# A change to a kernel

A Trainium2 kernel in raw Bass. Each change is traced through the code before it is run; then its result is given, and at the end why.

## The inputs

From the reference program:

~~~python
D_MODEL = 1024
BATCH = 1
SEQ = 512
DEPTH = 2
HEAD_DIM = 64
N_HEADS_A = 8
N_HEADS_B = 8
WIDTH_A = N_HEADS_A * HEAD_DIM
WIDTH_B = N_HEADS_B * HEAD_DIM
DILATED_CONFIGS = ((128, 1), (512, 4), (2048, 16))
SEG = 128
Q_BLOCK = 128
RET_HEADS = 4
RET_QK_DIM = D_MODEL // RET_HEADS
RET_V_DIM = 2 * D_MODEL // RET_HEADS
RET_CHUNK = 128
MLP_HIDDEN = 4 * D_MODEL
RMS_EPS = 1e-6
GN_EPS = 1e-6
EVEN_IN = 3 * WIDTH_A + 3 * WIDTH_B + N_HEADS_B
ODD_IN = 6 * D_MODEL
N_EVEN = (DEPTH + 1) // 2
N_ODD = DEPTH // 2
kernel_name = "hybrid_dilated_fox_retention_trunk"
_drawn_inputs = setup_inputs
def setup_inputs(seed: int = 0) -> dict:
    key = jax.random.key(seed)
    ks = jax.random.split(key, 12)
    f32 = jnp.float32
    out_scale = (2.0 * DEPTH) ** -0.5
    def dense(k, shape, fan_in, scale=1.0):
        return jax.random.normal(k, shape, f32) * (scale * fan_in ** -0.5)
    return {
        "x": jax.random.normal(ks[0], (BATCH, SEQ, D_MODEL), f32),
        "norm_mix_g": 1.0 + 0.02 * jax.random.normal(ks[1], (DEPTH, D_MODEL), f32),
        "norm_ffn_g": 1.0 + 0.02 * jax.random.normal(ks[2], (DEPTH, D_MODEL), f32),
        "even_w_in": dense(ks[3], (N_EVEN, D_MODEL, EVEN_IN), D_MODEL),
        "even_b_f": 2.0 + 0.5 * jax.random.normal(ks[4], (N_EVEN, N_HEADS_B), f32),
        "even_w_out": dense(ks[5], (N_EVEN, WIDTH_A + WIDTH_B, D_MODEL), WIDTH_A + WIDTH_B, out_scale),
        "odd_w_in": dense(ks[6], (N_ODD, D_MODEL, ODD_IN), D_MODEL),
        "odd_w_out": dense(ks[7], (N_ODD, 2 * D_MODEL, D_MODEL), 2 * D_MODEL, out_scale),
        "ffn_w_in": dense(ks[8], (DEPTH, D_MODEL, MLP_HIDDEN), D_MODEL),
        "ffn_w_out": dense(ks[9], (DEPTH, MLP_HIDDEN, D_MODEL), MLP_HIDDEN, out_scale),
        "final_g": 1.0 + 0.02 * jax.random.normal(ks[10], (D_MODEL,), f32),
    }
def setup_inputs(seed=0):
    import zlib
    import numpy as np
    out = dict(_drawn_inputs(seed))
    spreads = {}
    factors = {'norm_mix_g': 3.677, 'norm_ffn_g': 3.289, 'final_g': 2.927}
    for name, (base, spread) in spreads.items():
        noise = np.random.default_rng([zlib.crc32(name.encode()), seed]).standard_normal(out[name].shape)
        drawn = base * np.exp(spread * noise) if base else spread * noise
        out[name] = jnp.asarray(drawn.astype(out[name].dtype))
    for name, factor in factors.items():
        out[name] = (out[name] * factor).astype(out[name].dtype)
    return out
~~~

## The kernel

This version passes the check below. Parts that the changes do not touch are left out, as marked.

~~~python
from contextlib import ExitStack
import numpy as np
import concourse.bass as bass
from concourse import mybir
F32 = mybir.dt.float32
# ... lines 6 to 11 stand in the diff
S = 512
D = 1024
TT = S // P
KT = D // P
# ... lines 16 to 31 left out
FIRST = ((A11, B11), (A12, B21), (S1, T1), (S4, B22), (S2, T2), (S3, T3), (A22, T4))
# ... lines 33 to 45 left out
for _h in range(RH):
    SECTIONS += [("qk", _h), ("vg", _h)] + ([("out", _h // 2)] if _h % 2 else [])
SECTIONS += [("mlp", s) for s in range(2 * CHUNKS, 4 * CHUNKS)]
SECTION = {section: n for n, section in enumerate(SECTIONS)}
# ... lines 50 to 52 left out
def values_of(kind, n):
    if kind == "qk":
        return (0, 1, 2, 3) if n else (0, 1)
    return VALUES[{"mlp": n % 2, "vg": 0, "out": 1}[kind]]
def loads_of(kind, n):
    return (0, 1) if kind == "qk" else (B11, B21, "B12", B22)
USES = [(*section, v) for section in SECTIONS for v in values_of(*section)]
USE = {key: n for n, key in enumerate(USES)}
PRODUCT_KEYS = [(*section, v) for section in SECTIONS if section != ("qk", 0)
                for v in (QK_VALUES if section[0] == "qk" else values_of(*section))]
PRODUCT_COUNT = {key: n for n, key in enumerate(PRODUCT_KEYS)}
SUM_COUNT = {(section, v): 16 * n + 16 for v in (T1, T2, T3, T4)
             for n, section in enumerate(x for x in SECTIONS if x != ("qk", 0) and (x != ("qk", 2) or v in (T3, T4)))}
# ... lines 66 to 138 left out
E_PANELS = [("v", 0), ("qk", 0), ("qk", 1), ("qk", 2), ("v", 1), ("qk", 3), ("out", 0), ("out", 1)]
# ... lines 140 to 195 left out
def value_order(h):
    return (3, 2, 1, 0) if h % 2 else (0, 1, 2, 3)
def trunk(nc, x_in, norm_mix_g, norm_ffn_g, even_w_in, even_b_f, even_w_out, odd_w_in, odd_w_out,
# ... lines 199 to 207 left out
    with ExitStack() as ctx:
        def sb(name, shape, dt=F32):
            return ctx.enter_context(nc.sbuf_tensor(name, shape, dt))
        def sem(name):
            return ctx.enter_context(nc.semaphore(name))
# ... lines 213 to 216 left out
        x = sb("x", [P, TT, D])
        h_at = nc.sbuf_base
        hT = [sb(f"hT_{part}", [P, KT, S], F32R) for part in ("hi", "lo")]
        arena_r_at = nc.sbuf_base
        arena_r = sb("arena_r", [P, 16, S], F32R)
        gain_at = nc.sbuf_base
        gain = sb("gain", [P, D])
        arena_at = nc.sbuf_base
        arena = sb("arena", [P, 10752])
        x_q = nc.alloc_sbuf_tensor_at("x_q", [P, TT * D], F32R, offset=x_at)
        arena_q = nc.alloc_sbuf_tensor_at("arena_q", [P, 10752], F32R, offset=arena_at)
        arena_f = nc.alloc_sbuf_tensor_at("arena_f", [P, KT * NFOX], F32, offset=arena_r_at)
        gain_q = nc.alloc_sbuf_tensor_at("gain_q", [P, D], F32R, offset=gain_at)
        v_parts = nc.alloc_sbuf_tensor_at("v_parts", [P, TT, NFOX, 3 * HD], BF16, offset=x_at)
        v_rest = [nc.alloc_sbuf_tensor_at("v_rest_a", [P, S], F32, offset=arena_r_at + 12 * S * 4),
                  nc.alloc_sbuf_tensor_at("v_rest_f", [P, S], F32, offset=arena_at + 10240 * 4)]
        first_block = nc.alloc_sbuf_tensor_at("first_block", [P, P], F32, offset=arena_r_at + 6 * S * 4)
        o_odd = nc.alloc_sbuf_tensor_at("o_odd", [P, S], F32, offset=arena_r_at + 7 * S * 4)
        parts_r = nc.alloc_sbuf_tensor_at("parts_r", [P, 20 * P], F16, offset=arena_r_at + 13 * S * 4)
        parts_f = nc.alloc_sbuf_tensor_at("parts_f", [P, 20 * P], F16, offset=arena_at + 8960 * 4)
        parts_own = [nc.alloc_sbuf_tensor_at(f"parts_own{i}", [P, 20 * P], F16, offset=h_at + i * 5120) for i in range(2)]
# ... lines 238 to 243 stand in the diff
        ident = sb("ident", [P, P])
        causal = sb("causal", [P, P])
        bias_f = sb("bias_f", [NFOX, 1])
# ... lines 247 to 262 left out
        ROWS = (slice(0, HD), slice(HD, P))
        prob = arena[:, 4096:6656].rearrange("p (s n) -> p s n", s=2)
        table = arena[:, 7936:8960].rearrange("p (s n) -> p s n", s=2)
        delta = arena[:, 8960:9472]
        lncount = arena[:, 9472:9984]
        o_sb = [arena[:, 10240:10752], o_odd[:, :]]
        gate = arena[0:NFOX, 4096:6144].rearrange("p (s n) -> p s n", s=4)
        negc = o_sb[0][0:NFOX, :]
        zeros = arena[:, 10496:10752].bitcast(BF16)
        gain_rows = arena[0:KT, 6144:6272]
        gain_cols = arena[:, 6272:6280]
        xn = arena[:, 4096:6144].rearrange("p (s n) -> p s n", s=2)
        junk = arena[:, 6656:7680]
        xn_start = h_f[:, 4096:6144].rearrange("p (s n) -> p s n", s=2)
        junk_start = arena[:, 8192:9216]
        xn_end = h_f[:, 12288:14336].rearrange("p (s n) -> p s n", s=2)
        xn_last = h_f[:, 8192:10240].rearrange("p (s n) -> p s n", s=2)
        junk_end = h_f[:, 14336:15360]
        raw = raw_tiles[:, 0:2, :].rearrange("p i (c e n) -> p (i c) e n", c=2, e=2)
        raws = [raw_tiles[:, i, :] for i in range(4)]
        hf = arena[:, 4096:8192].rearrange("p (k n) -> p k n", k=8)
        a_ring = [arena_q[:, o:o + 2048].rearrange("p (a k n) -> p a k n", a=2, k=4) for o in (8192, 0, 2048)]
        s_tmp = gain[:, :].rearrange("p (k n) -> p k n", k=4)
        LOW, HIGH = slice(0, 256), slice(256, 512)
        H_BLOCK = {A11: 0, A12: 1, A22: 3, S1: 4, S4: 5, S2: 6, S3: 7}
        H_BLOCK_A21 = 2
        def a_blocks(stage):
            first, second = hf[:, 0:4], hf[:, 4:8]
            if stage == "out":
                return {"11": y_even[:, :, LOW], "12": y_odd[:, :, LOW], "21": y_even[:, :, HIGH], "22": y_odd[:, :, HIGH]}
            if stage == "odd":
                return {i: arena[:, o:o + 1024].rearrange("p (k n) -> p k n", k=4)
# ... lines 295 to 331 left out
        qf = arena[:, 6144:8192].rearrange("p (w k n) -> p w k n", w=2, k=2)
        QK_SUMS = {h: {"X": (2, 3), "Y": 0, "Z": 1} if h == 2 else {"X": (0, 1), "Y": 2, "Z": 3} for h in range(1, RH)}
        att_parts = arena_q[:, 8192:10752].rearrange("p (a n) -> p a n", a=2)
        att_tmp = arena[:, 0:1024].rearrange("p (s n) -> p s n", s=2)
        y_sb = arena[:, 0:2048].rearrange("p (t n) -> p t n", t=TT)
        decay = (arena[:, 2048:2560], gain[:, 0:512])
        y_even = arena[:, 2048:4096].rearrange("p (k n) -> p k n", k=4)
        y_odd = arena[:, 8192:10240].rearrange("p (k n) -> p k n", k=4)
        third_tmp = arena[:, 0:1024].rearrange("p (k n) -> p k n", k=4)
        out_ring = [[arena_q[:, o:o + 1024].rearrange("p (k n) -> p k n", k=4) for o in parts]
                    for parts in ((5120, 7168), (4096, 6144), (0, 1024))]
        rv_parts = [arena_q[:, o:o + 2048].rearrange("p (t n) -> p t n", t=TT) for o in (4096, 6144)]
        rv_f = arena[:, 6144:8192].rearrange("p (t n) -> p t n", t=TT)
        ATT_OFF = (0, 512, 896, 1152)
        QK_BANK = (2, 3, 0, 1)
        oT = [arena_r[:, 0:8, :], arena_r[:, 8:16, :]]
        bank = [ctx.enter_context(nc.psum_tensor(f"bank{i}", [P, 512], F32)) for i in range(5)]
# ... lines 349 to 371 left out
        x_landed = [sem(f"x_landed{t}") for t in range(TT)]
# ... lines 373 to 467 left out
        gn_ag = sem("gn_ag")
        gn_v = sem("gn_v")
        gn_r = sem("gn_r")
# ... lines 471 to 476 stand in the diff
        third_hi = sem("third_hi")
        third_lo = sem("third_lo")
        oa_hi = sem("oa_hi")
# ... lines 480 to 484 left out
        def _(sp):
            def load_x(t):
                sp.dma_start(x[:, t, :], x_tiles[t]).then_inc(x_landed[t], 16)
            def quarter(n, c, srcs):
                if n == 0:
                    pass
                else:
                    sp.wait_ge(lo_split, 4 * n + c - 3)
                for e, src in enumerate(srcs):
                    dst = raw[:, c, e, :]
                    if len(src.shape) == 3:
                        dst = dst.rearrange("p (w n) -> p w n", w=2)
                    sp.dma_start(dst, src).then_inc(raw_landed[c], 16)
# ... lines 498 to 521 left out
            with nc.allow_non_contiguous_dma(reason="eight biases, one a partition"):
                for dst, src in ((causal[:, :], c_causal), (delta, c_delta), (lncount, c_lncount),
                                 (bias_f[:, :], even_b_f.rearrange("a f -> f a"))):
                    sp.dma_start(dst, src).then_inc(const_landed, 16)
            sp.dma_start(wf[:, :, :], w_even[:, 6 * WA:6 * WA + NFOX].rearrange("(k p) n -> p k n", p=P)
                         ).then_inc(wf_landed, 16)
            def turn_parts(h):
                for units in TURNS:
                    sp.wait_ge(p_lo, 3 * h + units[-1] + 1)
                    if units[0] == 0 and h:
                        sp.wait_ge(pv_done, {13: 12, 14: 13, 15: 14}.get(h, h))
# ... lines 533 to 551 left out
            sp.wait_ge(pv_done, NHEAD)
            for t in range(TT):
                load_x(t)
            def split_done(key, half):
                sp.wait_ge(m_lo, split_count(*key, half))
            def added_by(section, values, half):
                for value in values:
                    sp.wait_ge(t_made[value][half], SUM_COUNT[section, value])
            def tile_free(key, half):
                kind, n, part = key
                if (kind, n) == ("mlp", 0):
                    tile = load_tile(key)
                    if tile < 2:
                        sp.wait_ge(lo_split, 4 * (PAN_O - 1) + 2 * tile + half + 1)
                    else:
                        sp.wait_ge(job_done, JOB_O - 4)
# ... lines 568 to 583 left out
            def block_in(key):
# ... lines 585 to 587 left out
                for half in range(2):
                    tile_free(key, half)
                    dst = raws[tile][:, 1024 * half:1024 * half + 1024].rearrange("p (k n) -> p k n", k=2)
                    if kind == "qk":
                        r0 = 512 * k + 256 * half
                        for kk in range(2):
                            src = w_odd[r0 + P * kk:r0 + P * kk + P, 0:2 * D].rearrange("p (w n) -> p w n", w=2)
                            sp.dma_start(dst[:, kk].rearrange("p (w n) -> p w n", w=2),
                                         src[:, :, 256 * n:256 * n + 256]).then_inc(m_landed[2 * tile + half], 16)
# ... lines 597 to 601 left out
                    elif kind == "vg":
                        w, r0, c0 = w_odd, 512 * k, 2 * D + 2 * D * c + 512 * n
                    else:
# ... lines 605 to 613 stand in the diff
            sp.wait_ge(tile_scaled, 1)
            sp.dma_start(out_tiles[token_tile(4, 2)][:, 512:D], xn_last[:, 0, 512:D]).then_inc(out_saved[0], 16)
            sp.wait_ge(first_done, 1)
            sp.dma_start(out_tiles[token_tile(4, 2)][:, 0:512], xn_last[:, 0, 0:512]).then_inc(out_saved[0], 16)
            sp.wait_ge(first_done, 2)
            sp.dma_start(out_tiles[token_tile(4, TT - 1)][:, 0:512], xn_last[:, 1, 0:512]).then_inc(out_saved[1], 16)
            sp.wait_ge(out_saved[0], 16 * 3)
            sp.wait_ge(out_saved[1], 16 * 3)
        @block.tensor
        def _(pe):
            def turn_xn(norm, t, blocks=range(2)):
                if norm or t:
                    pe.wait_ge(xn_ready, 4 * norm + t + 1)
                for b in blocks:
# ... lines 628 to 634 left out
                    dst = bank[4 + 2 * (t % 2) + b]
                    for k in range(4):
                        mm = pe.transpose(dst[:, P * k:P * k + P],
                                          xn_of(norm)[:, t % 2, P * (4 * b + k):P * (4 * b + k) + P], ident[:, :])
# ... lines 639 to 749 left out
            pe.transpose(bank[0][:, 0:KT], gain_rows, ident[0:KT, 0:KT]).then_inc(gain_turned, 1)
# ... lines 751 to 758 left out
            def scores_unit(h, u):
# ... lines 760 to 765 left out
                dst = bank[2 + q % 2]
# ... lines 767 to 929 left out
            def qk_part(h, q, part, tokens, waits):
                use = USE["qk", h, part]
                first = QK_BANK[q]
                for k in range(4):
                    if waits:
                        w_ready(use, k)
                    for i, (a, b) in enumerate(PASSES):
                        stat = w_slots[use_slot(use)][:, a, k, P * q:P * q + P]
                        if tokens is None:
                            mov, dst = h_ops[:, part:part + 3:2, b, k, :], bank[first][:, :].rearrange("p (t n) -> p t n", t=2)
                        else:
                            mov, dst = h_ops[:, part + 2 * tokens, b, k, :], bank[first][:, 256 * tokens:256 * tokens + 256]
# ... lines 942 to 964 left out
            def r_qk(h):
                for i, (op, value, to) in enumerate(QK_ORDER):
                    use = USE["qk", h, i // 2]
                    for m in range(2):
# ... lines 969 to 986 left out
                        if to == "X":
                            dst = bank[QK_SUMS[h]["X"][m]][:, 0:256]
                        else:
                            dst = bank[QK_SUMS[h][to]][:, 256 * m:256 * m + 256]
                        starts = i < 3 and (to == "X" or m == 0)
                        c = 256 * (i % 2) + P * m
                        for k in range(4):
                            for n, (p, q) in enumerate(PASSES):
                                mm = pe.matmul(dst, w_slots[use_slot(use)][:, p, k, c:c + P], h_ops[:, H_BLOCK[op], q, k, :],
# ... lines 996 to 998 left out
            def r_scores(h):
                for s in range(4):
# ... lines 1001 to 1004 left out
                    n = S - P * s
                    for k in range(2):
                        for i, (a, b) in enumerate(PASSES):
                            mm = pe.matmul(bank[s % 2][:, 0:n], rq_parts[:, a, 1, k, P * s:P * s + P],
                                           rq_parts[:, b, 0, k, S - n:S],
                                           start=(k == 0 and i == 0), stop=(k == 1 and i == 2))
                    mm.then_inc(rs_done, 1)
            def value_gate(h, i, tiles=range(2)):
                op, value = FIRST[i]
                use = USE["vg", h, value]
# ... lines 1015 to 1017 left out
                for b in tiles:
                    if i == 0 and h == 0:
                        pe.wait_ge(qk_lo, b + 1)
                    elif i == 0:
                        pe.wait_ge(qk_lo, QK_LO_BASE[h] + (4 + b if h == 2 else 2))
                    elif i == 1 and h == 0:
                        pe.wait_ge(h_copied, 16)
# ... lines 1025 to 1031 stand in the diff
                        pe.wait_ge(vg_copied[1], 2 * h + b + 1)
                    elif i == 4:
                        pe.wait_ge(vg_copied[0], 2 * h + b + 1)
                    elif i > 4:
# ... lines 1036 to 1041 left out
                                           w_slots[use_slot(use)][:, q, k, :],
                                           start=(i < 3 and k == 0 and n == 0), stop=(k == 3 and n == 2),
                                           skip_group_check=True)
                    mm.then_inc(p_done, 1)
# ... lines 1046 to 1052 stand in the diff
                    for i, (a, b) in enumerate(PASSES):
# ... lines 1054 to 1066 stand in the diff
                    mm = pe.transpose(bank[4 + t][:, P * k:P * k + P], y_sb[:, t, P * k:P * k + P], ident[:, :])
                mm.then_inc(yT_done, 1)
            TURNS = {(0, 0, 0): 3, (0, 0, 6): 2, (0, 1, 3): 1, (1, 0, 2): 0}
            def out_product(p, i, t):
# ... lines 1071 to 1077 left out
                elif i == 2:
                    pe.wait_ge(y_copied, 4 * h + 4)
# ... lines 1080 to 1083 left out
                for m, (k, n) in enumerate(order):
# ... lines 1085 to 1099 left out
                    operand = h_ops[:, H_BLOCK_A21, a] if (p, i) == (1, 5) else out_ring[i % 3][a]
# ... lines 1101 to 1108 left out
            for i in range(1, 7):
                value_gate(0, i)
            for t in value_order(0):
# ... lines 1112 to 1119 stand in the diff
                for i in range(1, 7):
                    value_gate(h, i)
                for t in value_order(h):
# ... lines 1123 to 1130 left out
        def _(act):
            def split(n, c, slot, first_job=None):
# ... lines 1133 to 1135 left out
                nc.scalar.activation(panel_quarter(slot, 0, c), raw[:, c], ACT.Copy).then_inc(hi_split, 1)
# ... lines 1137 to 1152 left out
            def half_sum(t):
                act.wait_ge(p_added, added(2 * CHUNKS - 1, 5, t - 2))
                act.wait_ge(ss_ready, 16 + TT - 2)
                if t == TT - 1:
                    act.wait_ge(half_square, 1)
                    act.wait_ge(var_ready, 17)
                column = slice(4, 5) if t == 2 else slice(0, 1)
                nc.scalar.activation(junk_end[:, 512:D], x[:, token_tile(4, t), 512:D], ACT.Square,
                                     accum_out=ssum[:, column]).then_inc(half_square, 1)
            def second_half_sum():
                act.wait_ge(p_added, added(2 * CHUNKS - 1, 6, 0))
                act.wait_ge(ss_ready, 16 + TT - 2)
                nc.scalar.activation(junk_end[:, 0:512], x[:, token_tile(4, 2), 0:512], ACT.Square,
                                     accum_out=ssum[:, 2:3]).then_inc(ss_ready, 1)
            def last_square(cols):
                tile, low = token_tile(4, TT - 1), cols == LOW
                act.wait_ge(ss_ready, 16 + TT - 1)
# ... lines 1170 to 1174 left out
                done = nc.scalar.activation(junk_end[:, cols], x[:, tile, cols], ACT.Square,
                                            accum_out=ssum[:, 1:2] if low else ssum[:, TT - 1:TT])
                done.then_inc(half_square if low else ss_ready, 1)
            def scaled_half(t):
# ... lines 1179 to 1181 left out
                nc.scalar.activation(half, half, ACT.Copy, scale=rstd[:, t:t + 1]).then_inc(tile_scaled if t == 2 else last_half, 1)
            def hT_parts(norm, t, blocks=range(2)):
                for b in blocks:
                    act.wait_ge(xnT_done, 8 * norm + 2 * t + b + 1)
                    c = P * token_tile(norm, t)
                    nc.scalar.activation(hT[0][:, 4 * b:4 * b + 4, c:c + P],
                                         bank[4 + 2 * (t % 2) + b][:, :].rearrange("p (k n) -> p k n", k=4),
                                         ACT.Copy).then_inc(hT_hi, 1)
            def turned_hi(norm, t, b):
                tile = token_tile(norm, t)
                c = P * (tile % 2)
                nc.scalar.activation(h_ops[:, 2 * (tile // 2) + b, 0, :, c:c + P],
                                     bank[4 + 2 * (t % 2) + b][:, :].rearrange("p (k n) -> p k n", k=4),
                                     ACT.Copy).then_inc(hT_hi, 1)
            def h_parts(norm, t):
                for b in range(2):
                    act.wait_ge(xnT_done, 8 * norm + 2 * t + b + 1)
                    src = bank[4 + 2 * (t % 2) + b][:, :].rearrange("p (k n) -> p k n", k=4)
# ... lines 1200 to 1203 left out
                    nc.scalar.activation(f32_block(norm, t, b), src, ACT.Copy).then_inc(h_copied, 1)
            def h_sum_hi(norm, op):
                act.wait_ge(s_made, sums_of(norm) + (S1, S2, S4, S3).index(op) + 1)
                nc.scalar.activation(h_ops[:, H_BLOCK[op], 0], a_source("odd" if norm in (2, 3) else 0, op),
                                     ACT.Copy).then_inc(hs_hi, 1)
            def use_hi(key, half):
# ... lines 1210 to 1218 left out
                nc.scalar.activation(w_flat(use_slot(use), 0, half), raws[tile][:, 1024 * half:1024 * half + 1024],
                                     ACT.Copy).then_inc(m_hi, 1)
# ... lines 1221 to 1223 left out
            def qk_value_hi(n, value):
# ... lines 1225 to 1227 left out
                src = raws[tile].rearrange("p (k n) -> p k n", k=4)[:, :, cols]
                dst = w_slots[use_slot(use)][:, 0, :, 256 * (i % 2):256 * (i % 2) + 256]
                for half in range(2):
# ... lines 1231 to 1236 left out
                    if value == T4:
                        k = slice(2 * half, 2 * half + 2)
                        nc.scalar.activation(dst[:, k], src[:, k], ACT.Copy).then_inc(m_hi, 1)
                if value != T4:
                    nc.scalar.activation(dst, src, ACT.Copy).then_inc(m_hi, 1)
# ... lines 1242 to 1246 left out
            def part_copy(g, n, b):
# ... lines 1248 to 1255 left out
                nc.scalar.activation(hidden_part(j, b, tokens), pair_of(first, b), ACT.Copy).then_inc(part_copied[n], 1)
# ... lines 1257 to 1272 left out
            def operand_hi(g, i):
# ... lines 1274 to 1282 left out
                nc.scalar.activation(a_ring[a_slot(g, i)][:, 0], a_source(1, op), ACT.Copy).then_inc(a_hi, 1)
            def mlp(g):
# ... lines 1285 to 1349 left out
                else:
# ... lines 1351 to 1360 left out
                    act.dma_start(out_tiles[token_tile(4, TT - 1)][:, 512:D], xn_last[:, 1, 512:D]).then_inc(out_saved[1], 16)
# ... lines 1362 to 1387 left out
            act.dma_start(ident[:, :], c_ident).then_inc(ident_landed, 16)
# ... lines 1389 to 1404 left out
            nc.scalar.activation(wf_stack[:, :, 0:32].rearrange("p k (a n) -> p k a n", a=4),
                                 wf.rearrange("p k (a n) -> p k a n", a=1).to_broadcast([P, KT, 4, NFOX]),
                                 ACT.Copy).then_inc(wf_hi, 1)
# ... lines 1408 to 1416 left out
            def output_hi(pair):
                act.wait_ge(oT_done, pair + 1)
                nc.scalar.activation(oT[0][:, pair, :], bank[7][:, :], ACT.Copy, scale=P_SCALE ** -1).then_inc(oT_hi, 1)
            def parts_hi(g, u):
# ... lines 1421 to 1424 left out
                nc.scalar.activation(hi_of(g, u), prob[:, g % 2, o:o + n], ACT.Copy, scale=P_SCALE).then_inc(p_hi, 1)
# ... lines 1426 to 1443 left out
            def value_second(j):
                q = value_count(j) % 4
                act.wait_ge(value_rest, value_count(j) + 1)
                nc.scalar.activation(v_parts[:, q, :, 2 * HD:3 * HD], v_rest[j // 17].rearrange("p (h n) -> p h n", h=NFOX),
                                     ACT.Copy).then_inc(value_mid, 1)
            for n, (kind, i) in enumerate(E_PANELS):
                for q in range(4):
# ... lines 1451 to 1459 left out
                    if kind == "v":
# ... lines 1461 to 1465 left out
                        nc.scalar.activation(v_parts[:, q, :, HD:2 * HD], bank[e_bank(j)][:, :].rearrange("p (h n) -> p h n", h=NFOX),
                                             ACT.Copy).then_inc(aev, 1)
                    if kind == "qk":
# ... lines 1469 to 1472 left out
                        st, src = pair % 2, bank[j % 2]
# ... lines 1474 to 1485 left out
                if n == 0:
                    act.wait_ge(job_done, GATE_JOB + 1)
                    nc.scalar.activation(gate[:, 2, :], bank[GATE_JOB % 2][32:GATE_COLS, :], ACT.Copy
# ... lines 1489 to 1504 left out
            def qk_copy(h, n):
                sums, value = QK_SUMS[h], (B11, T1, T2)[n]
                if n == 1:
                    act.wait_ge(p_done, product_done(("qk", h, value)))
                    nc.scalar.activation(qf[:, 1, :, HIGH], bank[sums["Y"]][:, :].rearrange("p (k n) -> p k n", k=2),
                                         ACT.Copy).then_inc(qk_copied[1], 1)
                    return
                for m in range(2):
                    act.wait_ge(p_done, product_done(("qk", h, value), m))
                    nc.scalar.activation(qf[:, n // 2, m, LOW], bank[sums["X"][m]][:, 0:256], ACT.Copy,
                                         scale=-1.0 if n else 1.0).then_inc(qk_copied[n], 1)
            def qk_part_hi(h, part):
                act.wait_ge(qk_summed, 4 * (h - 1) + (1, 2, 4)[part])
                w, tokens = ((0, LOW), (1, LOW), (1, HIGH))[part]
                nc.scalar.activation(rq_parts[:, 0, w, :, tokens], qf[:, w, :, tokens], ACT.Copy).then_inc(qk_hi, 1)
            def qk_last_hi(h, m):
                act.wait_ge(p_done, product_done(("qk", h, T4), m))
                nc.scalar.activation(rq_parts[:, 0, 0, m, HIGH], bank[QK_SUMS[h]["X"][m]][:, 0:256], ACT.Copy).then_inc(qk_hi, 1)
# ... lines 1523 to 1527 left out
            def r_qk_hi(h, q):
                act.wait_ge(qk_done, 4 * h + q + 1)
                src = bank[QK_BANK[q]]
                nc.scalar.activation(rq_parts[:, 0, q // 2, q % 2, :], src[:, :], ACT.Copy).then_inc(qk_hi, 1)
            def r_att_hi(h, s):
                o, n = ATT_OFF[s], S - P * s
                act.wait_ge(att_prod, 4 * h + s + 1)
                nc.scalar.activation(att_parts[:, 0, o:o + n], att_tmp[:, s % 2, 0:n], ACT.Copy).then_inc(att_hi, 1)
            def r_scale(h, t):
                n = value_order(h).index(t)
                act.wait_ge(gn_r, 4 * h + n + 1)
                act.wait_ge(y_part, 4 * h + n + 1)
# ... lines 1540 to 1552 stand in the diff
                    act.wait_ge(ro_done, 4 * h + 2)
# ... lines 1554 to 1560 stand in the diff
                    act.wait_ge(y_copied, 4 * h + {A11: 0, A12: 4, A22: 2}[op])
                else:
                    act.wait_ge(os_made, 4 * p + (S1, S2, S4, S3).index(op) + 1)
                nc.scalar.activation(out_ring[i % 3][0], a_source("out", op), ACT.Copy).then_inc(oa_hi, 1)
            def third_part_hi():
                act.wait_ge(third_made, 1)
                act.wait_ge(qk_done, 4)
                nc.scalar.activation(h_ops[:, H_BLOCK_A21, 0], third_tmp, ACT.Copy).then_inc(third_hi, 1)
            def vg_copy(h, n, b):
                act.wait_ge(p_done, use_done(USE["vg", h, FIRST[(0, 2, 3)[n]][1]], b))
# ... lines 1571 to 1576 left out
                dst, first = ((rv_f[:, b, :], 2), (y_sb[:, 2 + b, :], 0), (y_sb[:, b, :], 0))[n]
                nc.scalar.activation(dst, bank[first + b][:, :], ACT.Copy).then_inc(vg_copied[n], 1)
            def r_v_hi(h, t):
                if t < 2:
                    act.wait_ge(vg_summed, 6 * h + t + 1)
                    src = rv_f[:, t, :]
                else:
                    act.wait_ge(p_done, use_done(USE["vg", h, T4], t - 2))
                    src = bank[t][:, :]
                nc.scalar.activation(rv_parts[0][:, t, :], src, ACT.Copy).then_inc(v_hi, 1)
            def gate_silu(h, t):
                act.wait_ge(vg_summed, 6 * h + 2 + t + 1)
                nc.scalar.activation(y_sb[:, t, :], y_sb[:, t, :], ACT.Silu).then_inc(g_ready, 1)
            def r_head(h):
                vg = [("vg", h, v) for _, v in FIRST]
                if h == 0:
                    h_sum_hi(2, S1)
                    use_hi_both(vg[0])
                    for q, op in enumerate((S4, S2, S3)):
                        r_qk_hi(0, q)
                        h_sum_hi(2, op)
                    r_qk_hi(0, 3)
                    use_hi_both(vg[1])
# ... lines 1600 to 1607 stand in the diff
                    qk_copy(h, 2)
# ... lines 1609 to 1624 stand in the diff
                vg_copy(h, 0, 0)
                vg_copy(h, 0, 1)
                use_hi_both(vg[3])
                r_v_hi(h, 0)
                r_v_hi(h, 1)
                use_hi(vg[4], 0)
                vg_copy(h, 1, 0)
                use_hi(vg[4], 1)
                vg_copy(h, 1, 1)
                use_hi_both(vg[5])
# ... lines 1635 to 1638 left out
                use_hi_both(vg[6])
# ... lines 1640 to 1657 left out
            def r_out(p):
# ... lines 1659 to 1661 left out
                r_scale(h, 3)
                r_scale(h, 2)
                turned_copy(h, 0)
                turned_copy(h, 1)
                r_scale(h, 1)
                out_operand_hi(p, 1)
                turned_copy(h, 2)
                r_scale(h, 0)
                turned_copy(h, 3)
# ... lines 1671 to 1693 left out
        def _(dve):
# ... lines 1695 to 1736 left out
            def joined_variance(part):
# ... lines 1738 to 1741 left out
                dve.wait_ge(ss_ready, 16 + TT - 1)
# ... lines 1743 to 1745 left out
            def last_variance(part):
# ... lines 1747 to 1753 left out
                else:
                    dve.wait_ge(ss_ready, 16 + TT)
                dve.wait_ge(sum_joined, part + 1)
                own = ssum[:, 1:2] if part == 1 else ssum[:, TT - 1:TT]
                dst, done = (ssum[:, 0:1], sum_joined) if part == 1 else (var[:, TT - 1:TT], var_ready)
# ... lines 1759 to 1890 left out
            def query_lo(j, head):
                st, src = (2 * E_PANELS[5][1] + (j - e_first_job(5)) // 2) % 2, bank[j % 2]
                own = ROWS[head]
                done = nc.vector.scalar_tensor_tensor(
# ... lines 1895 to 1930 left out
            for n, (kind, i) in enumerate(E_PANELS):
                for q in range(4):
# ... lines 1933 to 1945 left out
                    if kind == "qk":
                        pair, which = 2 * i + q // 2, (q + (n == LAST_PANEL)) % 2
                        dve.wait_ge(aev, e_aev(j))
                        st, src = pair % 2, bank[j % 2]
# ... lines 1950 to 2190 left out
            def qk_value_lo(n, value):
                i = QK_VALUES.index(value)
                use, (tile, cols) = USE["qk", n, i // 2], qk_source(n, value)
                src = raws[tile].rearrange("p (k n) -> p k n", k=4)[:, :, cols]
                hi, lo = (w_slots[use_slot(use)][:, a, :, 256 * (i % 2):256 * (i % 2) + 256] for a in range(2))
                for half in range(2):
                    k = slice(2 * half, 2 * half + 2) if value == T4 else slice(0, 4)
                    if half == 0 or value == T4:
                        dve.wait_ge(m_hi, 2 * use + i % 2 + half + 1)
                        nc.vector.tensor_tensor(lo[:, k], src[:, k], hi[:, k].bitcast(F32), ALU.subtract).then_inc(m_lo, 1)
            def qk_made_here(value):
                (to, to_cols), (of, of_cols) = qk_source(2, B11), qk_source(2, "B12" if value == T1 else B22)
                dve.wait_ge(m_lo, split_count("qk", 2, B11 if value == T1 else T1, 1))
                for half in range(2):
                    dve.wait_ge(m_landed[2 * of + half], LANDED["qk", 2, 0 if value == T1 else 1])
                    k = slice(2 * half, 2 * half + 2)
# ... lines 2207 to 2228 left out
            def r_qk_lo(h, q):
                dve.wait_ge(qk_hi, 4 * h + q + 1)
                src = bank[QK_BANK[q]]
                hi, lo = (rq_parts[:, a, q // 2, q % 2, :] for a in range(2))
                nc.vector.tensor_tensor(lo, src[:, :], hi.bitcast(F32), ALU.subtract).then_inc(qk_lo, 1)
            def att_product(h, s):
                n = S - P * s
                if s == 0:
                    dve.wait_ge(decay_landed[h % 2], 16 * (h // 2) + 16)
# ... lines 2238 to 2244 stand in the diff
                    dve.wait_ge(att_ready, 4 * h)
                dve.wait_ge(rs_done, 4 * h + s + 1)
                nc.vector.tensor_tensor(att_tmp[:, s % 2, 0:n], bank[s % 2][:, 0:n], decay[h % 2][:, 0:n],
                                        ALU.mult).then_inc(att_prod, 1)
            def att_low(h, s):
                o, n = ATT_OFF[s], S - P * s
# ... lines 2251 to 2253 left out
            def r_norm(h):
# ... lines 2255 to 2264 left out
                for t in range(4):
# ... lines 2266 to 2276 left out
                    nc.vector.scalar_tensor_tensor(out=y_sb[:, t, :], in0=bank[4 + t][:, :], scalar=gn_mv[:, t, 0:1],
                                                   in1=y_sb[:, t, :], op0=ALU.subtract,
                                                   op1=ALU.mult).then_inc(y_part, 1)
            def out_stats(h, n):
                dve.wait_ge(ro_done, 4 * h + n + 1)
                t = value_order(h)[n]
                nc.vector.bn_stats(gn_stats[:, t, :], bank[4 + t][:, :]).then_inc(gn_st, 1)
            def out_spread(h, n):
                dve.wait_ge(gn_st, 4 * h + n + 1)
                t = value_order(h)[n]
# ... lines 2287 to 2289 left out
            def out_gated(h, n):
                t = value_order(h)[n]
                dve.wait_ge(g_ready, 4 * h + 4)
                nc.vector.scalar_tensor_tensor(out=y_sb[:, t, :], in0=bank[4 + t][:, :], scalar=gn_mv[:, t, 0:1],
                                               in1=y_sb[:, t, :], op0=ALU.subtract,
                                               op1=ALU.mult).then_inc(y_part, 1)
            def out_sum(p, which):
                a, h = a_blocks("out"), 2 * p + 1
                if which == S1:
                    dve.wait_ge(y_copied, 4 * h + 2)
# ... lines 2300 to 2311 left out
            def third_sum():
                a, h = a_blocks("out"), RH - 2
                dve.wait_ge(y_copied, 4 * h + 4)
# ... lines 2315 to 2334 left out
            def vg_sum(h, n, b):
                dve.wait_ge(vg_copied[(0, 2, 1)[n]], 2 * h + b + 1)
                dve.wait_ge(p_done, use_done(USE["vg", h, FIRST[(1, 4, 5)[n]][1]], b))
# ... lines 2338 to 2340 left out
            def r_v_lo(h, t):
                dve.wait_ge(v_hi, 4 * h + t + 1)
                src = rv_f[:, t, :] if t < 2 else bank[t][:, :]
                nc.vector.tensor_tensor(rv_parts[1][:, t, :], src, rv_parts[0][:, t, :].bitcast(F32),
                                        ALU.subtract).then_inc(v_lo, 1)
            def r_head(h):
                vg = [("vg", h, v) for _, v in FIRST]
# ... lines 2348 to 2513 left out
        def _(pool):
            nc.gpsimd.memset(arena[:, 10496:10752], 0.0).then_inc(zeros_made, 1)
# ... lines 2516 to 2555 left out
            def mask(h, tb, dst=None):
                own = table[:, h % 2, P * tb:P * tb + P]
                nc.gpsimd.tensor_tensor(own if dst is None else dst, own, causal[:, :], ALU.add).then_inc(mask_made, 1)
# ... lines 2559 to 2633 left out
            def add_tile(value, half, dst, src):
                part = slice(1024 * half, 1024 * half + 1024)
                pool.dma_start(raws[dst][:, part], raws[src][:, part], accum_op=ALU.add).then_inc(t_made[value][half], 16)
# ... lines 2637 to 2702 left out
            pool.dma_start(decay[0], c_decay[:, 0, :]).then_inc(decay_landed[0], 16)
            def gn_inv_std(h):
                for n, t in enumerate(value_order(h)):
# ... lines 2706 to 2711 stand in the diff
                    pool.wait_ge(hs_lo, 8)
                    pool.dma_start(decay[1], c_decay[:, 1, :]).then_inc(decay_landed[1], 16)
                for value in (T3, T2, T4):
                    weight_sum("vg", h, value)
                if h % 2 == 0:
# ... lines 2717 to 2722 stand in the diff
                weight_sum("out", h // 2, T3)
                weight_sum("out", h // 2, T2)
                weight_sum("out", h // 2, T4)
# ... lines 2726 to 2737 left out
def constants():
    p = np.arange(P)[:, None]
    j = np.arange(S)[None, :]
    eye = np.eye(P, dtype=np.float32)
    causal = np.where(np.arange(P)[None, :] > p, NEG, 0.0).astype(np.float32)
    dist = p + (S - P) - j
# ... lines 2744 to 2751 left out
def kernel(**inputs):
# ... lines 2753 to 2760 left out
    args.append(nc.dram_tensor("out_0", (1, S, D), F32, kind="ExternalOutput").ap())
    negc_dram = nc.dram_tensor("negc_dram", (NFOX, S), F32, kind="Internal").ap()
# ... lines 2763 to 2765 left out
~~~

## The check

Each version is built for the chip and then run in the instruction-level simulator with its race detector on. The run must end, and the outputs must be finite and agree with the reference within bounds. A version can fail by a data race, a semaphore race, a deadlock, NaN or inf, wrong values, a read of memory that it has not written, or a refusal by the build. The simulator fills memory that was never written with NaN and refuses most reads of bytes that still belong to an earlier tile.

## Change 1, to the kernel above

~~~diff
--- before.py
+++ after.py
@@ -6,6 +6,7 @@
 F32R = mybir.dt.float32r
 BF16 = mybir.dt.bfloat16
 F16 = mybir.dt.float16
+U16 = mybir.dt.uint16
 ALU = mybir.AluOpType
 ACT = mybir.ActivationFunctionType
 P = 128
@@ -238,6 +239,10 @@
         turned_main = nc.alloc_sbuf_tensor_at("turned_main", [P, 20 * P], F16, offset=arena_at + 6656 * 4)
         turned_own = [nc.alloc_sbuf_tensor_at(f"turned_own{i}", [P, 20 * P], F16, offset=h_at + (2 + i) * 5120)
                       for i in range(2)]
+        y_words = nc.alloc_sbuf_tensor_at("y_words", [P, TT, 4, P, 2], U16, offset=arena_at)
+        y_planes = nc.alloc_sbuf_tensor_at("y_planes", [P, 2, 4, TT, P], U16, offset=arena_at + 2048 * 4)
+        even_words = nc.alloc_sbuf_tensor_at("even_words", [P, 4, S, 2], U16, offset=arena_at + 2048 * 4)
+        y_turned = nc.alloc_sbuf_tensor_at("y_turned", [P, 2, 4, S], U16, offset=h_at + 2 * 2048 * 4)
         w_slots.append(nc.alloc_sbuf_tensor_at("w_raw", [P, 2, 4, 512], F32R, offset=raw_at + 4 * 4096))
         h_ops = nc.alloc_sbuf_tensor_at("h_ops", [P, 8, 2, 4, 256], F32R, offset=h_at)
         h_f = nc.alloc_sbuf_tensor_at("h_f", [P, 16384], F32, offset=h_at)
@@ -471,6 +476,8 @@
         y_part = sem("y_part")
         y_ready = sem("y_ready")
         yT_done = sem("yT_done")
+        y_parted = sem("y_parted")
+        y_landed = sem("y_landed")
         y_copied = sem("y_copied")
         os_made = sem("os_made")
         third_made = sem("third_made")
@@ -605,9 +612,15 @@
                         w, r0, c0 = w_oout, 1024 * n + 512 * k, 512 * c
                     src = w[r0 + 256 * half:r0 + 256 * half + 256, c0:c0 + 512].rearrange("(k p) n -> p k n", p=P)
                     sp.dma_start(dst, src).then_inc(m_landed[2 * tile + half], 16)
+            def turn_even(h):
+                sp.wait_ge(y_parted, 8 * (h // 2) + 8)
+                sp.dma_start_transpose(y_turned.rearrange("p e k (t n) -> p (e k t) n", n=P),
+                                       y_planes.rearrange("p e k t n -> p (e k t n)")).then_inc(y_landed, 16)
             for section in SECTIONS:
                 for part in loads_of(*section):
                     block_in((*section, part))
+                if section in (("vg", 1), ("vg", 3)):
+                    turn_even(section[1] - 1)
             for t in range(2):
                 sp.wait_ge(xn_ready, 16 + 2 * t + 1)
                 sp.dma_start(out_tiles[token_tile(4, t)], xn_end[:, t, :]).then_inc(out_saved[t], 16)
@@ -1025,7 +1038,7 @@
                     elif i == 1 and h == 2:
                         pe.wait_ge(o_added, out_added(0, 2, b))
                     elif i == 1:
-                        pe.wait_ge(y_copied, 4 * (h - 1) + b + 1)
+                        pe.wait_ge(y_part, 4 * (h - 1) + b + 1)
                     elif i == 2:
                         pe.wait_ge(att_prod, 4 * h + 4)
                     elif i == 3:
@@ -1046,7 +1059,7 @@
             def r_values(h, t):
                 pe.wait_ge(att_ready, 4 * h + t + 1)
                 if h % 2 and t >= 2:
-                    pe.wait_ge(y_copied, 4 * (h - 1) + t + 1)
+                    pe.wait_ge(y_part, 4 * (h - 1) + t + 1)
                 for s in range(t + 1):
                     pe.wait_ge(v_lo, 4 * h + s + 1)
                     o = ATT_OFF[s] + P * (t - s)
@@ -1054,13 +1067,6 @@
                         mm = pe.matmul(bank[4 + t][:, :], att_parts[:, a, o:o + P], rv_parts[b][:, s, :],
                                        start=(s == 0 and i == 0), stop=(s == t and i == 2))
                 mm.then_inc(ro_done, 1)
-            def r_turn(h):
-                for k in range(4):
-                    for t in range(4):
-                        if k == 0:
-                            pe.wait_ge(y_ready, 4 * h + t + 1)
-                        mm = pe.transpose(bank[4 + k][:, P * t:P * t + P], y_sb[:, t, P * k:P * k + P], ident[:, :])
-                    mm.then_inc(yT_done, 1)
             def turn_tile(h, t):
                 pe.wait_ge(y_ready, 4 * h + 3 - t + 1)
                 for k in range(4):
@@ -1112,8 +1118,6 @@
                 r_values(0, t)
             for h in range(1, RH):
                 r_qk(h)
-                if h % 2:
-                    r_turn(h - 1)
                 value_gate(h, 0, (0,))
                 r_scores(h)
                 value_gate(h, 0, (1,))
@@ -1540,13 +1544,15 @@
                 nc.scalar.activation(y_sb[:, t, :], y_sb[:, t, :], ACT.Copy,
                                      scale=gn_rstd[:, t:t + 1]).then_inc(y_ready, 1)
             def turned_copy(h, n):
-                act.wait_ge(yT_done, 4 * h + n + 1)
-                if h % 2 == 0:
-                    dst, src = y_even[:, n, :], bank[4 + n][:, :]
-                else:
-                    t = value_order(h)[n]
-                    dst, src = y_odd[:, :, P * t:P * t + P], bank[4 + t][:, :].rearrange("p (k n) -> p k n", k=4)
+                act.wait_ge(yT_done, 4 * (h // 2) + n + 1)
+                t = value_order(h)[n]
+                dst, src = y_odd[:, :, P * t:P * t + P], bank[4 + t][:, :].rearrange("p (k n) -> p k n", k=4)
                 nc.scalar.activation(dst, src, ACT.Copy).then_inc(y_copied, 1)
+            def joined_words(h):
+                act.wait_ge(y_landed, 16 * (h // 2) + 16)
+                for e in range(2):
+                    for k in (slice(0, 2), slice(2, 4)):
+                        nc.scalar.activation(even_words[:, k, :, e], y_turned[:, e, k, :], ACT.Copy).then_inc(y_copied, 1)
             def out_operand_hi(p, i):
                 op, h = SECOND[i][0], 2 * p + 1
                 if i == 0:
@@ -1554,7 +1560,7 @@
                 elif i == 1:
                     act.wait_ge(ro_done, 4 * h + 4)
                 elif i == 2:
-                    act.wait_ge(yT_done, 4 * h + 4)
+                    act.wait_ge(yT_done, 4 * (h // 2) + 4)
                 else:
                     act.wait_ge(p_done, use_done(USE["out", p, SECOND[i - 3][1]]))
                 if op in (A11, A12, A22):
@@ -1600,8 +1606,8 @@
                 else:
                     qk_early(h)
                     if h % 2:
-                        r_scale(h - 1, 0)
-                        r_scale(h - 1, 1)
+                        for t in range(TT):
+                            r_scale(h - 1, t)
                     qk_copy(h, 1)
                     qk_value_hi(h, T3)
                     qk_part_hi(h, 0)
@@ -1609,16 +1615,12 @@
                     qk_value_hi(h, T4)
                     use_hi_both(vg[0])
                     qk_part_hi(h, 1)
-                    if h % 2:
-                        r_scale(h - 1, 2)
-                        r_scale(h - 1, 3)
                     qk_part_hi(h, 2)
                     qk_last_hi(h, 0)
                     qk_last_hi(h, 1)
                     use_hi_both(vg[1])
                     if h % 2:
-                        for n in range(4):
-                            turned_copy(h - 1, n)
+                        joined_words(h - 1)
                 for n in range(4):
                     r_att_hi(h, n)
                 use_hi_both(vg[2])
@@ -2238,7 +2240,7 @@
                 if s == 0 and h == 0:
                     dve.wait_ge(hs_lo, 8)
                 if s == 0 and h % 2:
-                    dve.wait_ge(yT_done, 4 * (h - 1) + 4)
+                    dve.wait_ge(y_parted, 8 * (h // 2) + 8)
                 if s >= 2:
                     dve.wait_ge(att_ready, 4 * h + s - 1)
                 elif h:
@@ -2706,6 +2708,10 @@
                     pool.wait_ge(gn_v, 4 * h + n + 1)
                     nc.gpsimd.tensor_tensor(gn_rstd[:, t:t + 1], gn_var[:, t:t + 1], half_neg[:, :],
                                             ALU.pow).then_inc(gn_r, 1)
+            def part_words(h, t):
+                pool.wait_ge(y_ready, 4 * h + t + 1)
+                for e in range(2):
+                    nc.gpsimd.tensor_copy(y_planes[:, e, :, t, :], y_words[:, t, :, :, e]).then_inc(y_parted, 1)
             for h in range(RH):
                 weight_sum("vg", h, T1)
                 if h == 0:
@@ -2717,6 +2723,8 @@
                     for value in (T1, T3, T2, T4):
                         qk_weight_sum(h + 1, value)
                     gn_inv_std(h)
+                    for t in range(TT):
+                        part_words(h, t)
                     continue
                 weight_sum("out", h // 2, T1)
                 gn_inv_std(h)
~~~

### Trace

1. The hunks in order.
 - A U16 dtype.
 - Four views: `y_words` on arena floats 0..2047, `y_planes` and `even_words` on 2048..4095, `y_turned` at `h_at + 16384`, 8192 bytes.
 - Semaphores `y_parted`, `y_landed`.
 - SP `turn_even` after sections ("vg",1) and ("vg",3).
 - PE: `value_gate` i==1 and `r_values` t>=2 wait on `y_part`; `r_turn` and its call are gone.
 - ACT: `turned_copy` is odd-only, `joined_words` is new, `yT_done` is rescaled, and four `r_scale` calls move before `qk_copy(h, 1)`.
 - DVE: `att_product` waits on `y_parted`.
 - Pool: `part_words` follows `gn_inv_std` for even heads.

2. Layout. `y_words` has 4·4·128·2 = 4096 halfwords, 8192 bytes, exactly `y_sb`. Element (t,k,n,e) is half e of `y_sb[:, t, 128k+n]`. The Pool copy has `[P,4,128]` on both sides, SBUF only, U16 to U16. A 128-column block (e,k,t) of `y_planes` holds token p by channel n, and its turn lands as `y_turned[n, e, k, 128t+token]`. ACT then writes `even_words[n, k, token, e]`, which is `y_even[:, k, token]` as fp32. Old `r_turn` put tile t, channels of k, in `bank[4 + k]` columns `P*t`, so the layouts agree.

3. Are the copies bit-exact? ScalarE computes in fp32; a U16 value is at most 65535, below 2^24, so conversion both ways returns the same halfword, and the output is SBUF, where 2-byte elements are allowed. The transpose is issued from SP, the element is two bytes, the destination is SBUF and 128 partitions is a multiple of 16. The Trainium skill's DMA page names bf16 and fp16 as the 2-byte types for this path; U16 has the same width, and no printed line shows the builder testing more than that. A small doubt remains.

4. Does `y_planes` destroy `decay[0]`, arena 2048..2559, too early? The first `part_words(0, 0)` waits `y_ready` 1, from ACT `r_scale(0, 0)` in `r_head(1)`. ACT ran `r_att_hi(0, 3)` before that, waiting `att_prod` 4, so all four reads of `decay[0]` are complete. For head 2 the same chain uses `att_prod` 12. The reload of `decay[0]` for head 2 is left out. Pair 0's operands in `y_even` were read by ACT in `r_out(0)`, before `r_scale(2, 0)`, and by DVE before head 2's `y_part`, on which that scale waits.

5. Is `y_turned` on live operands? One `h_ops` block is 2·4·256·4 = 8192 bytes, so offset 16384 is block 2, `H_BLOCK_A21`. After head 0's qk no entry of `H_BLOCK` maps to 2; FIRST uses A11, A12, A22 and the S blocks. Head 0's reads are over before its values reach `y_ready`. Block 2 next receives `third_part_hi`, after `third_made`, made after `third_sum` waits `y_copied` 12. That count is head 2's four `joined_words` copies, so the reads of `y_turned` have ended. The second transpose waits `y_parted` 16, reached through ACT scales issued after `joined_words(0)`.

6. Do `even_words` and `y_planes` collide? `joined_words(0)` waits `y_landed` 16, the full completion of the transpose, which has then read all of `y_planes`. Head 2 waits 32. Only one transpose is in flight at a time, so no partial count of another can meet the wait.

7. Counts. Each even head gives 4 tiles × 2 = 8 `y_parted`: 8 and 16, matching `8 * (h // 2) + 8` in SP (h = 0, 2) and DVE (h = 1, 3). `y_copied` stays four per head: 2 halves e × 2 slices, so 4, 8, 12, 16. `yT_done` comes only from `turn_tile`: 4 for head 1, 8 for head 3. `turned_copy(1, n)` waits n+1, `turned_copy(3, n)` waits 4+n+1, and `out_operand_hi` waits 4 and 8. No other printed wait names `yT_done`.

8. Does removing `r_turn` leave PE unguarded? It had held PE until all of `y_ready`, and banks 4..7 were later guarded by `y_copied`. Their last reader is now DVE's `bank[4 + t]` read carrying `y_part`. `value_gate(1, 1)` waits `y_part` 1 and 2 for b = 0, 1 where it formerly waited for copies of banks 4 and 5; `r_values(1, 2)` and `(1, 3)` wait 3 and 4. `r_norm` runs t = 0..3 in order, and `r_scale` touches only SBUF. At h = 3 the counts are 9..12. All bank reads are covered.

9. Who overwrites `y_sb` while Pool reads it? DVE's `att_tmp` on floats 0..1023: `att_product(1, 0)` waits `y_parted` 8. ACT's `vg_copy` into `y_sb` follows `joined_words`, which waits the transpose, itself behind `y_parted` 8. GpSimd cores do not order consecutive instructions between them, but both waits want the full count of eight completions, and Pool does not read its own `y_planes`.

10. Can the queues lock? Pool at `part_words(0, 0)` needs ACT past `qk_early(1)`; the qk sums for head 1 are issued earlier on Pool. `r_scale(0, 3)` needs `gn_r` 4, issued before `part_words`, and `y_part` 4 from `r_norm(0)`, whose `ro_done` 4 precedes `r_qk(1)` on PE. Pool then continues to vg 1's sums, first needed at `use_hi_both(vg[2])`, after `joined_words`.

11. SP reaches `turn_even(0)` only after vg 1's four loads. Do these need ACT beyond `joined_words(0)`? They take four raw tiles from vg 0 and qk 1, whose last splits, T4, come before `use_hi_both(vg[0])` on ACT; the sums of qk 1 are already on Pool. The rest of `tile_free` is left out, but a section's four loads fit the four tiles. Out 0's loads wait behind the transpose, which waits only on `y_ready`. Head 3 repeats this with 16 and 32.

12. Weighing: no printed access lacks an order and no count is off. The riskiest new access is `even_words` written over `y_planes`, closed by `act.wait_ge(y_landed, 16 * (h // 2) + 16)`. Remaining doubt is the U16 transpose at the build and the omitted tile waits. The version is expected to pass.

Verdict before the run: it passes the check (chance of passing: 80 in 100).

### Result

The version read memory that it had not written, or went out of bounds.

~~~text
RuntimeError: Attempt to read data for sbuf tensor y_words_65 (id: 32) accessed memory that's potentially conflicting with
  - arena (line 211, 
~~~

## Trying a fix

The message, cut after `arena (line 211,`, refuses a read of `y_words_65` because its bytes conflict with `arena`. `y_sb` is a view of `arena`; ACT's `r_scale` last writes it through that tensor. Pool's `part_words` then reads those bytes through `y_words`, a separate tensor placed at `arena_at`. That allocation line sets the fault off: the order is sound, but the bytes still belong to `arena`. The same slip waits in reverse at `even_words`: `joined_words` writes through it, and the operand copies read through `y_even`, a view of `arena`. `y_planes` and `y_turned` are each written and read through one name. A repair can make both halfword views part of `arena`, as `zeros` does with `bitcast(BF16)`. Changing the two definitions mends every use, without touching copies or counts.

~~~diff
--- before.py
+++ after.py
@@ -240,7 +240,7 @@
         turned_own = [nc.alloc_sbuf_tensor_at(f"turned_own{i}", [P, 20 * P], F16, offset=h_at + (2 + i) * 5120)
                       for i in range(2)]
-        y_words = nc.alloc_sbuf_tensor_at("y_words", [P, TT, 4, P, 2], U16, offset=arena_at)
+        y_words = arena[:, 0:2048].bitcast(U16).rearrange("p (t k n e) -> p t k n e", t=TT, k=4, e=2)
         y_planes = nc.alloc_sbuf_tensor_at("y_planes", [P, 2, 4, TT, P], U16, offset=arena_at + 2048 * 4)
-        even_words = nc.alloc_sbuf_tensor_at("even_words", [P, 4, S, 2], U16, offset=arena_at + 2048 * 4)
+        even_words = arena[:, 2048:4096].bitcast(U16).rearrange("p (k n e) -> p k n e", k=4, e=2)
         y_turned = nc.alloc_sbuf_tensor_at("y_turned", [P, 2, 4, S], U16, offset=h_at + 2 * 2048 * 4)
         w_slots.append(nc.alloc_sbuf_tensor_at("w_raw", [P, 2, 4, 512], F32R, offset=raw_at + 4 * 4096))
~~~

Both views now name `arena`, so Pool reads what ACT wrote under the same tensor, and `y_even` reads what `joined_words` wrote. Each slice of 2048 floats gives 4096 halfwords, matching 4·4·128·2 and 4·512·2; no semaphore or count moves. The risks are the shape that `bitcast` returns, for which `zeros` is the likely model, and what the first stop hid: the U16 transpose, its block layout, and left-out waits. They leave a pass likelier than not. Chance of passing: 72 in 100.

The patched version passed the check.

The run confirms that both arena views pass as bitcasts, and that `y_planes` and `y_turned` may stay separate tensors. The U16 transpose passes too. The two changed lines ran together, so neither is proven alone; the message names only `y_words`, and the slip at `even_words` is inferred from the code. The patch quiets the ownership check: addresses, bytes, copies and waits are as before (not run on a chip). It gives up no part of the change.

## Why change 1 failed

The deciding rule is the stated check's: with most reads, this Pool copy's among them, bytes must be read under the tensor that last wrote them. Before the change `r_turn` read `y_sb` and `turned_copy` wrote `y_even`, both views of `arena`. Only the checker objects: the address, the bytes and the wait on `y_ready` are the same under either name, and a chip operand is just a start address with steps and counts, as the Trainium skill's SBUF page states.

The trace in hindsight. Step 2 stopped short, though its sizes and layout are right. It showed "`y_words` has 4·4·128·2 = 4096 halfwords, 8192 bytes, exactly `y_sb`" and took equal bytes as enough, without asking under which tensor they had been written. Listing the writers of the tile would have shown `arena` views, while the Pool reader named a freshly allocated tensor.

The kernel also showed the safe form: `zeros = arena[:, 10496:10752].bitcast(BF16)` changes the dtype without a new allocation, and `att_parts` is an ordinary slice of the one tensor `arena_q`.

Step 6 ordered `even_words` against `y_planes` but missed that `y_even` reads those bytes as `arena`. Step 12 ranked that write as the riskiest access and rested on the order alone. Step 3's doubt about a U16 transpose is answered by the patched version, which still transposes U16 views and passes. The semaphore totals of steps 7 and 8 hold. Step 1 miscounts the moved scales: `r_scale(h - 1, 0)` and `r_scale(h - 1, 1)` already stood before `qk_copy(h, 1)`, so only two of the four move; this has no part in the fault. Step 11 says that the transpose waits only on `y_ready`; SP waits for `y_parted`, which Pool's copies raise after their own waits on `y_ready`. This has no part in the fault either.

To carry over. When a change adds an `alloc_sbuf_tensor_at` alias to reinterpret live data, check that each read of the shared bytes, through the alias or through the older tensor, names the tensor that last wrote them; matching addresses and ordered semaphores do not satisfy this checker, while a bitcast of the written tensor does.
